# A change to a kernel

A Trainium2 kernel in Tile. Each change is traced through the code before it is run; then its result is given, and at the end why.

## The inputs

From the reference program:

~~~python
D_MODEL = 2048
BATCH = 1
SEQ = 512
DEPTH = 2
DEC_BATCH = 1
DEC_SEQ = 64
PAST_LEN = 128
CHUNK = 64
N_EVEN = (DEPTH + 1) // 2
N_ODD = DEPTH // 2
A_HEADS = 8
A_HEAD_DIM = 128
A_WIDTH = A_HEADS * A_HEAD_DIM
IDX_HEADS = 16
IDX_DIM = 64
IDX_W_SCALE = (IDX_HEADS * IDX_DIM) ** -0.5
TOPK_MAX = 256
A_QBLOCK = 32
N_BUCKETS = 32
MAX_DISTANCE = 128
B_HEAD_DIM = 64
B_WIDTH = D_MODEL
B_HEADS = B_WIDTH // B_HEAD_DIM
B_GROUPS = 4
B_HPG = B_HEADS // B_GROUPS
B_STATE = 128
CONV_W = 4
B_CONV_DIM = B_WIDTH + 2 * B_GROUPS * B_STATE
DT_MIN = 1e-3
DT_MAX = 1e-1
C_HEADS = 16
Q_LORA = 512
KV_LORA = 512
QK_NOPE = 128
QK_ROPE = 64
V_DIM = 128
C_WIDTH = C_HEADS * V_DIM
ROPE_THETA = 10000.0
MLA_SCALE = (QK_NOPE + QK_ROPE) ** -0.5
C_QBLOCK = 128
ALPHA = (2 * DEPTH) ** 0.25
BETA = (8 * DEPTH) ** -0.25
EPS = 1e-5
SPLIT0 = (A_WIDTH, A_WIDTH, A_WIDTH, A_WIDTH, IDX_HEADS * IDX_DIM, IDX_DIM, IDX_HEADS, B_WIDTH, B_CONV_DIM, B_HEADS)
W_IN0 = sum(SPLIT0)
~~~

The reference program's inputs, by name, type and shape:

~~~text
x_prompt: float32 [1, 512, 2048]
x_sample: float32 [1, 64, 2048]
cache_a_k: float32 [1, 1, 128, 8, 128]
cache_a_v: float32 [1, 1, 128, 8, 128]
cache_a_kidx: float32 [1, 1, 128, 64]
state_b_conv: float32 [1, 1, 3, 3072]
state_b_ssm: float32 [1, 1, 32, 64, 128]
cache_c_latent: float32 [1, 1, 128, 512]
cache_c_krope: float32 [1, 1, 128, 64]
t5_bias: float32 [32, 8]
w_in0: float32 [1, 2048, 10352]
w_out0: float32 [1, 3072, 2048]
conv_w: float32 [1, 4, 3072]
conv_b: float32 [1, 3072]
dt_bias: float32 [1, 32]
a_log: float32 [1, 32]
d_skip: float32 [1, 32]
ssm_norm_w: float32 [1, 2048]
ln0_g: float32 [1, 2048]
ln0_b: float32 [1, 2048]
w_in1: float32 [1, 2048, 3136]
q_norm_w: float32 [1, 512]
kv_norm_w: float32 [1, 512]
w_uq: float32 [1, 512, 3072]
w_ukv: float32 [1, 512, 4096]
w_out1: float32 [1, 2048, 2048]
ln1_g: float32 [1, 2048]
ln1_b: float32 [1, 2048]
~~~

## The kernel

This version passes the check below. Parts that the changes do not touch are left out, as marked.

~~~python
import math
from contextlib import ExitStack
import numpy as np
import concourse.bass as bass
import concourse.tile as tile
from concourse import mybir
from concourse._compat import with_exitstack
import concourse._compat as _compat
def _warn_once_fixed(msg, *args, **kwargs):
    kwargs.pop("level", None)
    pass
_compat.warn_once_per_call_stack = _warn_once_fixed
# ... lines 13 to 22 left out
OP = mybir.AluOpType
AX = mybir.AxisListType
PSUM = bass.MemoryType.PSUM
DRAM = bass.MemoryType.DRAM
T = 576
TP = 512
TS = 64
HALF = 288
# ... lines 31 to 45 left out
GC = G_D + 16
# ... lines 47 to 56 left out
def tile_step(ctx, tc, io, units, n_units):
    nc = tc.nc
    V, A, PL, PE, SP = nc.vector, nc.scalar, nc.gpsimd, nc.tensor, nc.sync
    gp = ctx.enter_context(tc.tile_pool(name="gp", bufs=1))
    wp = ctx.enter_context(tc.tile_pool(name="wp", bufs=4))
    xp = ctx.enter_context(tc.tile_pool(name="xp", bufs=1))
    sm = ctx.enter_context(tc.tile_pool(name="sm", bufs=4))
    pp = ctx.enter_context(tc.tile_pool(name="pp", bufs=2, space=PSUM))
    dp = ctx.enter_context(tc.tile_pool(name="dp", bufs=1, space=DRAM))
    mixs = dp.tile([24, 128, T], F32, name="mixs")
    ys = dp.tile([16, 128, T], F32, name="ys")
    gts = dp.tile([16, 128, T], F32, name="gts")
    gsc = dp.tile([8, 128, 640], F32, name="gsc")
# ... lines 70 to 87 stand in the diff
        lo = wp.tile([128, 1024], F32R, name="wlo", tag="wlo")
        parts = [(raw[:, :n], slice(0, n))] if not isinstance(raw, tuple) else [
            (r[:, :512], slice(512 * q, 512 * q + 512)) for q, r in enumerate(raw)]
        for r, c in parts:
            A.copy(hi[:, c], r)
            eng.tensor_sub(lo[:, c], r, hi[:, c].bitcast(F32))
        wts["hi", u], wts["lo", u] = hi, lo
        wts["raw", u] = None
    def w_extra(u, pool):
        w_load(u)
        raw = wts["raw", u]
        hi, lo = (pool.tile([128, 1024], F32R, name=f"x{i}{u}", tag=f"x{i + 2 * (u % 4)}") for i in range(2))
        A.copy(hi, raw)
        V.tensor_sub(lo, raw, hi.bitcast(F32))
# ... lines 102 to 108 stand in the diff
        raw, hi, lo = (wts[a, u] for a in ("raw", "hi", "lo"))
        if load:
            SP.dma_start(raw[:, c], dram_ap(io["wall"], units[u][0] + 256 * q, [[1024, 128], [1, 256]]))
        else:
            A.copy(hi[:, c], raw[:, c])
            V.tensor_sub(lo[:, c], raw[:, c], hi[:, c].bitcast(F32))
    def w_get(u):
        w_split(u)
        w_split(u + 1)
        return wts["hi", u], wts["lo", u]
    def w_ahead(u):
        w_split(u + 2)
        w_load(u + 3)
        w_load(u + 4)
    bg = []
    width = [2]
    def spawn(g):
        bg.append(g)
        return g
    def tick(n=1):
        for _ in range(n):
            for g in list(bg[:width[0]]):
                try:
                    next(g)
                except StopIteration:
                    bg.remove(g)
    def drain():
        while bg:
            tick()
    ucur = [0]
    def take():
        ucur[0] += 1
        return ucur[0] - 1
    def mm3(out, hi, lo, xh, xl, start, stop):
        for a, b, s in ((hi, xh, 0), (hi, xl, 1), (lo, xh, 2)):
            for hf in range(2):
                PE.matmul(out(hf), a, b(hf), start=start and s == 0, stop=stop and s == 2)
    def psd():
        return pp.tile([128, 2, 512], F32, name="pd", tag="d")
    def pss():
        return pp.tile([128, 512], F32, name="ps", tag="s")
    def pst():
        return pp.tile([128, 512], F32, name="pt", tag="t")
    def dense_block(mv, nk, post, m=128, mid=None):
        ps = psd()
        for u8 in range(nk // 8):
            u = take()
            hi, lo = w_get(u)
            if mid is not None and u8 == 1:
                mid()
            for q in range(2):
                for kk in range(4 * q, 4 * q + 4):
                    k = u8 * 8 + kk
                    xh, xl = mv(k)
                    mm3(lambda hf: ps[:m, hf, :HALF], hi[:, kk * 128:kk * 128 + m], lo[:, kk * 128:kk * 128 + m],
                        lambda hf: xh[:, hf * HALF:(hf + 1) * HALF], lambda hf: xl[:, hf * HALF:(hf + 1) * HALF],
                        k == 0, k == nk - 1)
                if q == 0:
                    w_ahead(u)
                else:
                    wts["hi", u] = wts["lo", u] = None
                if not (q == 1 and u8 == nk // 8 - 1):
                    tick()
        post(ps)
        tick()
    def dense_pair(mv, nk, posts, pre=None, every=2):
        pss_ = [psd(), psd()]
        for u8 in range(nk // 8):
            us = [take(), take()]
            ww = []
            for u in us:
                w_split(u)
                ww.append((wts["hi", u], wts["lo", u]))
            w_load(us[1] + 1)
            for kk in range(8):
# ... lines 184 to 186 left out
                xh, xl = mv(k)
                for ps, (hi, lo) in zip(pss_, ww):
                    mm3(lambda hf: ps[:, hf, :HALF], hi[:, kk * 128:kk * 128 + 128], lo[:, kk * 128:kk * 128 + 128],
                        lambda hf: xh[:, hf * HALF:(hf + 1) * HALF], lambda hf: xl[:, hf * HALF:(hf + 1) * HALF],
                        k == 0, k == nk - 1)
                if kk == 0:
                    w_split(us[1] + 1)
                    w_load(us[1] + 2)
                if (kk + 1) % every == 0 and k < nk - 1:
                    tick()
            for u in us:
                wts["hi", u] = wts["lo", u] = None
        for ps, post in zip(pss_, posts):
            post(ps)
            tick()
    def ev(ps):
        return ps[:, :, :HALF]
    def two(ap):
        return ap.rearrange("p (h n) -> p h n", h=2)
    cg = gp.tile([128, GC], F32, name="cg")
    ident = cg[:, G_ID:G_ID + 128]
    onecol = cg[:, G_ONE:G_ONE + 1]
    def stat_rows(srcs, count, ln, c0, n, outs, early=False, fill=()):
        tiles = [(c, min(128, c0 + n - c)) for c in range(c0, c0 + n, 128)]
        w = len(tiles)
        p = pst()
        for j, s in enumerate(srcs):
            for i, (c, m) in enumerate(tiles):
# ... lines 215 to 217 left out
        fill = list(fill)
        st = sm.tile([128, 6, 8], F32, name="st", tag="st", bufs=2)
        ns = len(srcs)
        V.tensor_scalar(st[:, 0:ns, 0:w], p[:, 0:16].rearrange("p (a b) -> p a b", b=8)[:, :ns, 0:w],
                        1.0 / count, None, op0=OP.mult)
        x, r, t = st[:, 5, 0:w], st[:, 3, 0:w], st[:, 4, 0:w]
        mean, nm = st[:, 0, 0:w], st[:, 2, 0:w]
        def spread(v, o):
            p1 = pss()
            p2 = pst() if n > 512 else None
            for i, (c, m) in enumerate(tiles):
                d = p1[:, c - c0:c - c0 + m] if i < 4 else p2[:, :m]
                PE.matmul(d, v[:, i:i + 1].to_broadcast([128, 128]), ident[:, 128 - m:], start=True, stop=True)
            k = min(n, 512)
            A.copy(o[:, c0:c0 + k], p1[:, :k])
            if n > 512:
                V.tensor_copy(o[:, c0 + 512:c0 + n], p2[:, :n - 512])
        if ln:
            V.tensor_scalar(nm, mean, -1.0, None, op0=OP.mult)
            V.tensor_mul(t, mean, mean)
            V.scalar_tensor_tensor(x, st[:, 1, 0:w], EPS, t, op0=OP.add, op1=OP.subtract)
        else:
            V.tensor_scalar(x, mean, EPS, None, op0=OP.add)
        V.tensor_scalar(t.bitcast(I32), x.bitcast(I32), 1, None, op0=OP.logical_shift_right)
        V.tensor_scalar(r.bitcast(I32), t.bitcast(I32), -1, 0x5f3759df, op0=OP.mult, op1=OP.add)
        for _ in range(3):
            V.scalar_tensor_tensor(t, r, -0.5, r, op0=OP.mult, op1=OP.mult)
# ... lines 245 to 249 left out
            V.scalar_tensor_tensor(r, t, 1.5, r, op0=OP.add, op1=OP.mult)
# ... lines 251 to 253 left out
        yield lambda d: [PE.matmul(d[:, c - c0:c - c0 + m], nm[:, i:i + 1].to_broadcast([128, 128]),
                                   ident[:, 128 - m:], start=False, stop=i == w - 1) for i, (c, m) in enumerate(tiles)]
# ... lines 256 to 262 left out
    def softmax_parts(big, npt, qk, vn, vs, out):
        S, PT = {}, {}
        for step in range(7):
# ... lines 266 to 268 left out
            if 0 <= j < 5:
                s = S.pop(j)
                p = pst()
                pt = big.tile([128, 512], F32, name="pt", tag="pt", bufs=npt)
                if j < 4:
                    for k in range(j + 1):
                        PE.transpose(p[:, k * 128:(k + 1) * 128], s[:, k * 128:(k + 1) * 128], ident)
                    A.copy(pt[:, 0:(j + 1) * 128], p[:, 0:(j + 1) * 128])
                else:
                    for a in range(2):
                        PE.transpose(p[:96, 128 * a:128 * a + 128], s[:, 96 * a:96 * a + 96], ident)
                    A.copy(pt[:96, 0:128].rearrange("p (a n) -> p a n", n=64),
# ... lines 281 to 283 left out
            if j >= 0:
                pt = PT.pop(j)
# ... lines 286 to 294 left out
    def normalise(s, n, rows_, nm, scale=1.0, src=None):
        sums = sm.tile([128, 2], F32, name="sums", tag="sums")
        A.activation(s[:rows_, :n], (s if src is None else src)[:rows_, :n], AF.Exp, bias=nm[:rows_], scale=scale,
                     accum_out=sums[:rows_, 0:1])
        V.reciprocal(sums[:rows_, 1:2], sums[:rows_, 0:1])
        V.tensor_scalar(s[:rows_, :n], s[:rows_, :n], sums[:rows_, 1:2], None, op0=OP.mult)
    fpool = [tc.alloc_tile_pool(name="fp", bufs=20)]
    lp = tc.alloc_tile_pool(name="lp", bufs=1, side="right")
    def f():
        return fpool[0].tile([128, 584], F32, name="f", tag="f")
    def fr():
        return fpool[0].tile([128, 584], F32R, name="fr", tag="f")
    xh = [xp.tile([128, T], F32R, name=f"xh{k}") for k in range(16)]
    xl = [xp.tile([128, T], F32R, name=f"xl{k}") for k in range(16)]
    cl = lp.tile([128, LC], F32, name="cl")
    xraw = {}
    def x_load(k):
        if k < 16:
            xraw[k] = f()
            SP.dma_start(xraw[k][:, :T], io["xT"][k])
    def x_split(k):
        r = xraw.pop(k)
        A.copy(xh[k], r[:, :T])
        V.tensor_sub(xl[k], r[:, :T], xh[k].bitcast(F32))
# ... lines 319 to 354 left out
        for src, n in ((ikp, 512), (iks, 192)):
# ... lines 356 to 362 left out
    def small_proj(b):
# ... lines 364 to 382 left out
        A.activation(z, z, AF.Exp, scale=-1.0)
        V.tensor_scalar(w, z, 2.0, None, op0=OP.add)
# ... lines 385 to 390 left out
        V.scalar_tensor_tensor(q, q, 1.0, z, op0=OP.add, op1=OP.mult)
        V.tensor_scalar(w, dtx, 0.0, None, op0=OP.max)
        V.scalar_tensor_tensor(dtn, q, 2.0, w, op0=OP.mult, op1=OP.add)
# ... lines 394 to 410 left out
        for a, m in enumerate((cen, tri)):
            p, p2 = pss(), pst()
# ... lines 413 to 464 left out
    def t5_prep():
# ... lines 466 to 476 left out
        for h in range(8):
            p, p2 = pss(), pst()
# ... lines 479 to 489 left out
    mvx = lambda k: (xh[k], xl[k])
    iqs = {}
    def post_iq(j):
        def post(ps):
            if j == 0:
                for i in (1, 2, 3):
                    W[i] = f()
            X_ = []
            for par in range(2):
                x = lp.tile([128, T], F32R, name="iqx", tag="RG"[par], bufs=2)
                a, b = (slice(0, 64), slice(64, 128))[::1 if par == 0 else -1]
                pv = ps[a, :, :HALF]
                A.copy(two(x[a]), pv)
                V.tensor_sub(two(x[b]), pv, two(x[a].bitcast(F32)))
                X_.append(x)
            spawn(idx_pair(j, X_))
            if j == 7:
                spawn(topk())
# ... lines 508 to 517 left out
    dense_pair(mvx, 16, [post_b0, post_iq(0)], pre=pre_x)
# ... lines 519 to 525 left out
    def post_conv(cb, key):
        def post(ps):
            raw = f()
            PL.memset(raw[:, 0:3], 0.0)
            PL.tensor_scalar(raw[:, 515:518], cl[:, L_ST + 3 * cb:L_ST + 3 * cb + 3], 1.0, None, op0=OP.mult)
            A.copy(raw[:, 3:291], ps[:, 0, 0:288])
            A.copy(raw[:, 291:515], ps[:, 1, 0:224])
            A.copy(raw[:, 518:582], ps[:, 1, 224:288])
            PL.tensor_scalar(bco[:, cb, 0, :], raw[:, 512:515], 1.0, None, op0=OP.mult)
            PL.tensor_scalar(bco[:, cb, 1, :], raw[:, 579:582], 1.0, None, op0=OP.mult)
            acc = f()
            a = acc[:, :579]
            w = lambda j: cw[:, 4 * cb + j:4 * cb + j + 1]
            V.tensor_scalar(a, raw[:, 0:579], w(0), cbias[:, cb:cb + 1], op0=OP.mult, op1=OP.add)
            for j in range(1, 4):
                V.scalar_tensor_tensor(a, raw[:, j:j + 579], w(j), a, op0=OP.mult, op1=OP.add)
            A.activation(raw[:, :579], a, AF.Tanh)
            V.scalar_tensor_tensor(raw[:, :579], raw[:, :579], 1.0, a, op0=OP.add, op1=OP.mult)
            X[key] = raw
# ... lines 545 to 548 left out
    def silu_from(ps, dst=None):
        zh, th = f(), f()
        A.activation(two(zh[:, :T]), ev(ps), AF.Copy, scale=0.5)
        A.activation(th[:, :T], zh[:, :T], AF.Tanh)
        V.scalar_tensor_tensor(zh[:, :T], th[:, :T], 1.0, zh[:, :T], op0=OP.add, op1=OP.mult)
        return zh
    def post_z(key):
        def post(ps):
            X[key] = silu_from(ps)
# ... lines 558 to 560 left out
    def ssd(g):
# ... lines 562 to 567 left out
        p, p2 = pss(), pst()
# ... lines 569 to 578 left out
        p, p2 = pss(), pst()
# ... lines 580 to 634 left out
        for j in range(4):
# ... lines 636 to 678 left out
            t1 = lp.tile([128, 448], F32, name="tmp", tag="tmp", bufs=2)
# ... lines 680 to 696 left out
        rb = f()
# ... lines 698 to 719 left out
    def post_a(kind, h):
        def post(ps):
            if kind == "g":
                ATT["g", h] = silu_from(ps)
                return
            t = f()
            A.copy(two(t[:, :T]), ev(ps))
            ATT[kind, h] = t
            if kind == "k":
                SP.dma_start(fo["ak"][h], t[:, :T])
            if kind == "v":
                SP.dma_start(fo["av"][h], t[:, :T])
        return post
    def attn_a(h, ap_):
# ... lines 734 to 748 left out
        p, p2 = pss(), pst()
# ... lines 750 to 752 left out
        def hl(n, tag, bufs=1):
            return [ap_.tile([128, n], F32R, name=tag, tag=tag + x, bufs=bufs) for x in "hl"]
# ... lines 755 to 785 left out
        for step in range(6):
# ... lines 787 to 789 left out
            if j >= 0:
                s = S.pop(j)
                p = pst()
                if j < 4:
# ... lines 794 to 797 left out
                    src = p[:, 0:128 * (j + 1)].rearrange("p (k n) -> p k n", n=128)
# ... lines 799 to 827 left out
    for kind, h in order[:-1]:
        dense_block(mvx, 16, post_a(kind, h))
        if kind == "v":
            if ap_ is None:
                drain()
                lp.release()
                ap_ = tc.alloc_tile_pool(name="apool", bufs=1, side="right", reuse_waits="tile")
            spawn(attn_a(h, ap_))
    ar = []
    arp = []
# ... lines 838 to 842 left out
    def pre_m(k):
        if k == 16:
            drain()
            for i in W:
                W[i] = None
            ap_.release()
            arp.append(tc.alloc_tile_pool(name="arp", bufs=1, side="right", reuse_waits="tile"))
            ar.extend(arp[0].tile([128, T if a < 8 else 704], F32R, name=f"ar{a}") for a in range(16))
# ... lines 851 to 853 left out
    def m_conv(k):
        m_load(k)
        r = mraw.pop(k)
        h, l = mvm(k)
        A.copy(h[:, :T], r[:, :T])
        V.tensor_sub(l[:, :T], r[:, :T], h[:, :T].bitcast(F32))
    def mvm(k):
        return (xh[k], xl[k]) if k < 16 else (ar[k - 16][:, :T], ar[k - 8][:, :T])
    Y, XR = {}, {}
    S12 = []
    def res_load(o, src, tile_=None):
        if o < 16 and o not in XR:
            XR[o] = f() if tile_ is None else tile_
            SP.dma_start(XR[o][:, :T], src[o])
            if src is ys:
                c = G_LN + 16 + o
                A.activation(XR[o][:, :T], XR[o][:, :T], AF.Identity, bias=cg[:, c:c + 1])
    def post_out(o, src):
        def post(ps, c=slice(0, T), eng=PL):
            if o not in Y:
                res_load(o, src)
                Y[o] = f()
            x, y = XR[o], Y[o]
            n = c.stop - c.start
            v = two if n == T else (lambda ap: ap)
            V.scalar_tensor_tensor(v(y[:, c]), v(x[:, c]), ALPHA, ev(ps) if n == T else ps, op0=OP.mult, op1=OP.add)
            if not S12:
                S12.extend([f(), f()])
                A.copy(S12[0][:, :T], y[:, :T])
                A.activation(S12[1][:, :T], y[:, :T], AF.Square)
            else:
                A.activation(x[:, c], y[:, c], AF.Square)
                eng.tensor_add(S12[0][:, c], S12[0][:, c], y[:, c])
                eng.tensor_add(S12[1][:, c], S12[1][:, c], x[:, c])
            if c.stop == T:
                XR[o] = None
            if 1 < o + 1 < 16:
                res_load(o + 1, src)
        return post
    LNR = []
    o_src = [io["xT"]]
    dense_block(mvx, 16, post_a("g", 7), mid=lambda: [m_conv(k) for k in range(4)])
    dense_pair(mvm, 24, [post_out(0, io["xT"]), post_out(1, io["xT"])], pre=pre_m, every=1)
    for o in range(2, 15):
        dense_block(mvm, 24, post_out(o, io["xT"]))
    ou = [take() for _ in range(3)]
    qu = [take() for _ in range(8)]
    for u in ou + qu[:1]:
        w_split(u)
    w_load(qu[1])
    w_load(qu[2])
    arp.append(tc.alloc_tile_pool(name="lnp", bufs=1, side="right", reuse_waits="tile"))
    LNR.extend(arp[1].tile([128, T], F32, name=f"lnr{j}") for j in range(2))
    cq = []
    with tc.manual_schedule():
        hc = [slice(0, HALF), slice(HALF, T)]
        po = [psd(), psd()]
        o15 = post_out(15, io["xT"])
        def out_half(hf, k0, k1):
            for k in range(k0, k1):
                w = slice(128 * (k % 8), 128 * (k % 8) + 128)
                hi, lo = wts["hi", ou[k // 8]], wts["lo", ou[k // 8]]
                mh, ml = mvm(k)
                for i, (m, x) in enumerate(((hi, mh), (hi, ml), (lo, mh))):
                    PE.matmul(po[hf][:, 0, :HALF], m[:, w], x[:, hc[hf]], start=(k == 0 and i == 0),
                              stop=(k == 23 and i == 2))
        def ext(e, eng):
            u = qu[4 + e]
            w_load(u)
            raw = wts["raw", u]
            for q in range(2):
                h, l, c = ar[4 * e + q][:, :512], ar[4 * e + 2 + q][:, :512], slice(512 * q, 512 * q + 512)
                A.copy(h, raw[:, c])
                eng.tensor_sub(l, raw[:, c], h.bitcast(F32))
            wts["raw", u] = None
            if e < 2:
                w_load(u + 2)
        def sub(o, hf):
            y = Y[o][:, hc[hf]]
            PL.tensor_add(y, y, LNR[1][:, hc[hf]])
        def scale(o, hf):
            y, c = Y[o][:, hc[hf]], G_LN + o
            V.scalar_tensor_tensor(y, y, cg[:, c:c + 1], LNR[0][:, hc[hf]], op0=OP.mult, op1=OP.mult)
            A.activation(xh[o][:, hc[hf]], y, AF.Identity, bias=cg[:, c + 16:c + 17])
        def rest(o, hf):
            c = G_LN + 16 + o
            V.scalar_tensor_tensor(xl[o][:, hc[hf]], Y[o][:, hc[hf]], cg[:, c:c + 1], xh[o][:, hc[hf]].bitcast(F32),
                                   op0=OP.add, op1=OP.subtract)
            if hf == 1:
                SP.dma_start(ys[o], Y[o][:, :T])
        def tiles_(o0, o1, hf, between={}):
            for o in range(o0, o1):
                scale(o, hf)
# ... lines 947 to 951 left out
        def release(us):
            for u in us:
                wts["hi", u] = wts["lo", u] = None
        LAG = 2
        pq = [psd(), psd()]
        def quad(s0, s1):
            for s in range(s0, s1):
                hf, i = divmod(s, 16 + LAG)
                for p in range(2):
# ... lines 961 to 963 left out
                    for b in (2 * p, 2 * p + 1):
                        out = pq[p][:, b % 2, :HALF]
                        if k < 8:
                            w = slice(128 * k, 128 * k + 128)
                            hi, lo = wts["hi", qu[b]][:, w], wts["lo", qu[b]][:, w]
                        else:
                            q, w = (k - 8) // 4, slice(128 * (k % 4), 128 * (k % 4) + 128)
                            hi, lo = ar[4 * b + q][:, w], ar[4 * b + 2 + q][:, w]
                        for j, (m, x) in enumerate(((hi, xh[k]), (hi, xl[k]), (lo, xh[k]))):
                            PE.matmul(out, m, x[:, hc[hf]], start=(k == 0 and j == 0), stop=(k == 15 and j == 2))
                    if k == 15:
                        for b in (2 * p, 2 * p + 1):
                            if hf == 0:
                                cq.append(f())
                            A.copy(cq[b][:, hc[hf]], pq[p][:, b % 2, :HALF])
        out_half(0, 0, 24)
        o15(po[0][:, 0, :HALF], hc[0], V)
        st = stat_rows(S12, 2048, True, 0, HALF, LNR, early=True)
# ... lines 982 to 985 left out
        w_split(qu[1])
        w_load(qu[3])
# ... lines 988 to 995 left out
        w_split(qu[2])
        w_load(qu[4])
# ... lines 998 to 1000 left out
        w_split(qu[3], PL)
        w_load(qu[5])
        sub(7, 0)
        o15(po[1][:, 0, :HALF], hc[1], PL)
        release(ou)
        fill = [lambda: scale(8, 0), lambda: scale(9, 0), lambda: rest(8, 0), lambda: scale(10, 0),
                lambda: rest(9, 0), lambda: scale(11, 0), lambda: rest(10, 0), lambda: rest(11, 0)]
        st = stat_rows(S12, 2048, True, HALF, HALF, LNR, early=True, fill=fill)
# ... lines 1009 to 1011 left out
        ext(0, PL)
# ... lines 1013 to 1027 left out
        w_load(nu)
        w_load(nu + 1)
        quad(9, 11)
        next(st)
        for o in range(16):
            sub(o, 1)
        quad(11, 12)
        tiles_(12, 16, 0)
        quad(12, 15)
        tiles_(0, 4, 1)
        quad(15, 20)
        for a in range(4, 16, 2):
            tiles_(a, a + 2, 1)
            quad(16 + a, 18 + a)
        release(qu[:4])
        w_split(nu)
# ... lines 1044 to 1070 stand in the diff
        rg = stat_rows([s], 512, False, 0, T, [rb])
        next(rg)
        yield
# ... lines 1074 to 1095 stand in the diff
            A.dma_start(dst[b + 32:b + 64, :T], src[b:b + 32, :T])
    ropet = []
    def rope_load():
        for a in range(2):
            ropet.append(f())
            SP.dma_start(ropet[a][:, :T], io["rope"][:, a])
    def rope(t, sw, n):
        PL.tensor_mul(sw[:n, :T], sw[:n, :T], ropet[1][:n, :T])
        V.tensor_mul(t[:n, :T], t[:n, :T], ropet[0][:n, :T])
        V.tensor_add(t[:n, :T], t[:n, :T], sw[:n, :T])
    def post_kr(ps):
        t, sw = f(), f()
        A.copy(two(t[:64, :T]), ev(ps)[:64])
        swap_halves(sw, t, 64)
        spawn(finish_kr(t, sw))
    def finish_kr(t, sw):
        yield
        rope(t, sw, 64)
# ... lines 1114 to 1133 stand in the diff
    def half_unit(ps, hi, lo, base, mh, ml, n):
        for k in range(4):
            w = slice(base + 128 * k, base + 128 * k + 128)
            mm3(lambda hf: ps[:, hf, :n], hi[:, w], lo[:, w],
                lambda hf: mh[k][:, hf * n:(hf + 1) * n], lambda hf: ml[k][:, hf * n:(hf + 1) * n], k == 0, k == 3)
            if k == 1:
                tick()
    for p_ in range(8):
        if p_ % 2 == 0:
            u = take()
            hi, lo = w_get(u)
        ps = psd()
        half_unit(ps, hi, lo, 512 * (p_ % 2), cqh, cql, HALF)
# ... lines 1147 to 1149 left out
        A.copy(two(t[:, :T]), ev(ps))
# ... lines 1151 to 1154 left out
        tick()
    finish_qr(7, *turn)
    drain()
    ropet.clear()
    fpool[0].release()
    cp = tc.alloc_tile_pool(name="cp", bufs=2, reuse_waits="tile")
# ... lines 1161 to 1164 left out
    for d0, n, src in ((0, 512, krs[:, 0:512]), (512, 128, io["krp"]), (640, 64, krs[:, 512:576])):
        r = cp.tile([128, 512], F32, name="s", tag="s", bufs=2)
        SP.dma_start(r[0:64, :n], src)
        SP.dma_start(r[64:128, :n], src)
        A.copy(krh[:, d0:d0 + n], r[:, :n])
        V.tensor_sub(krl[:, d0:d0 + n], r[:, :n], krh[:, d0:d0 + n].bitcast(F32))
    def attn_c(h, knh, knl, qr, vn):
        par = h % 2
        vc = slice(128 * par, 128 * par + 128)
        g = cp.tile([128, T], F32, name="gate", tag="gate", bufs=1)
        SP.dma_start(g, gts[h])
        def qk(i):
# ... lines 1177 to 1179 left out
            qs, ks = slice(q0, q0 + r), slice(k0, k0 + n)
            PE.matmul(p[:r, :n], xh[h][:, qs], knh[:, ks], start=True, stop=False)
            PE.matmul(p[:r, :n], xh[h][:, qs], knl[:, ks], start=False, stop=False)
            PE.matmul(p[:r, :n], xl[h][:, qs], knh[:, ks], start=False, stop=False)
            PE.matmul(p[:r, :n], qr[:, qs], krh[:, ks], start=False, stop=False)
            PE.matmul(p[:r, :n], qr[:, qs], krl[:, ks], start=False, stop=True)
            if i < 4:
                V.memset(p[0:64, 128 * i + 64:128 * i + 128], NEG)
            nm = sm.tile([128, 2], F32, name="nmc", tag="nmc")
            V.tensor_reduce(nm[:r, 0:1], p[:r, :n], axis=AX.X, op=OP.max)
            V.tensor_scalar(nm[:r, 1:2], nm[:r, 0:1], -C_SCALE, None, op0=OP.mult)
            s = cp.tile([128, 512], F32, name="s", tag="s", bufs=2)
            normalise(s, n, r, nm[:, 1:2], scale=C_SCALE, src=p)
# ... lines 1193 to 1199 stand in the diff
                done[h] = 1
        for _ in softmax_parts(cp, 2, qk, lambda kt: vn[:, kt, vc],
                               lambda a: vn[:96, 4 + a, vc], out):
            yield
    def need(h):
        while h >= 0 and h not in done:
            tick()
    width[0] = 1
    for pr_ in range(8):
        u = take()
        hi, lo = w_get(u)
        for par in range(2):
            h = 2 * pr_ + par
            ps = psd()
            half_unit(ps, hi, lo, 512 * par, cqh, cql, HALF)
            A.copy(two(xh[h]), ev(ps))
            V.tensor_sub(two(xl[h]), ev(ps), two(xh[h].bitcast(F32)))
            if par == 0:
                w_ahead(u)
            tick()
# ... lines 1220 to 1222 left out
        for par in range(2):
            x = cp.tile([128, T], F32R, name="qrx", tag="qrx", bufs=4)
            a, b = (slice(0, 64), slice(64, 128))[::1 if par == 0 else -1]
            A.copy(x[a], t[a])
            V.tensor_sub(x[b], t[a], x[a].bitcast(F32))
            qrx.append(x)
        u = take()
        hi, lo = w_get(u)
        kns = []
        for par in range(2):
            ps = psd()
            half_unit(ps, hi, lo, 512 * par, lah, lal, 352)
# ... lines 1235 to 1237 left out
            A.copy(two(kh), ps[:, :, :352])
            V.tensor_sub(two(kl), ps[:, :, :352], two(kh.bitcast(F32)))
            kns.append((kh, kl))
            if par == 0:
                w_ahead(u)
            tick()
        u = take()
        hi, lo = w_get(u)
        need(2 * pr_ - 3)
        vn = cp.tile([128, 6, 256], F32, name="vn", tag="vn", bufs=2)
        for tt in range(3):
            ps = psd()
            for hf in range(2):
                c0, m = tok[2 * tt + hf]
                for k in range(4):
                    w = slice(256 * k, 256 * k + 256)
                    for s, (a, b) in enumerate(((lah, hi), (lal, hi), (lah, lo))):
# ... lines 1255 to 1258 left out
                if hf == 0:
                    tick()
            m = tok[2 * tt][1]
            A.copy(vn[:m, 2 * tt:2 * tt + 2], ps[:m, :, :256])
            tick()
        for par in range(2):
            spawn(attn_c(2 * pr_ + par, *kns[par], qrx[par], vn))
    def pre_o(k):
        need(k)
        if k == 15:
            drain()
            cp.release()
# ... lines 1271 to 1277 stand in the diff
    dense_pair(mvx, 16, [post_out(0, ys), post_out(1, ys)], pre=pre_o, every=1)
    for o in range(2, 12):
        dense_block(mvx, 16, post_out(o, ys))
        if o >= 8:
            w_extra(n_units - 12 + o, tp)
    us = []
    for b in range(4):
        us.append([take(), take()])
        for u in us[b]:
            w_split(u)
        res_load(12 + b, ys)
    LNR.extend(tp.tile([128, T], F32, name=f"lnr{j}") for j in range(2))
    with tc.manual_schedule():
        pb = [psd(), psd()]
        cut = 320
        hc = [slice(0, cut), slice(cut, T)]
        hn = [cut, T - cut]
        bank = [[pb[b % 2][:, b // 2, :n] for b in range(4)] for n in hn]
        posts = [post_out(12 + b, ys) for b in range(4)]
        def half(b, hf, k0=0, k1=16):
            c = hc[hf]
            for k in range(k0, k1):
                w = slice(128 * (k % 8), 128 * (k % 8) + 128)
                hi, lo = wts["hi", us[b][k // 8]], wts["lo", us[b][k // 8]]
                for i, (m, x) in enumerate(((hi, xh[k]), (hi, xl[k]), (lo, xh[k]))):
                    PE.matmul(bank[hf][b], m[:, w], x[:, c], start=(k == 0 and i == 0), stop=(k == 15 and i == 2))
        def sums(b, hf, eng):
            posts[b](bank[hf][b], hc[hf], eng)
        def fin(o, hf, eng):
# ... lines 1307 to 1309 left out
            if eng is A:
                A.activation(d, y, AF.Identity, scale=cg[:, j:j + 1], bias=cg[:, j + 16:j + 17])
            else:
                eng.tensor_scalar(d, y, cg[:, j:j + 1], cg[:, j + 16:j + 17], op0=OP.mult, op1=OP.add)
            if hf == 0:
                SP.dma_start(fo["y"][o, :, hc[0]], y)
            elif o == p:
                src = Y[p][:, cut - n:T].rearrange("p (a n) -> p a n", n=n)
                SP.dma_start(fo["y"][o - 1:o + 1, :, hc[1]].rearrange("a p n -> p a n"), src)
        def norm0(o):
            y = Y[o][:, hc[0]]
            eng = PL if o % 3 == 2 else V
# ... lines 1322 to 1353 left out
        def on_bank(i):
            PE.matmul(bank[1][i], ident, Y[on_pe[i]][:, c], start=True, stop=False)
            minus(bank[1][i])
# ... lines 1357 to 1360 left out
        for o in on_pl:
            PL.tensor_add(Y[o][:, c], Y[o][:, c], LNR[1][:, c])
        for o in range(16):
# ... lines 1364 to 1366 left out
            V.tensor_mul(y, bank[1][on_pe.index(o)] if o in on_pe else y, LNR[0][:, c])
            fin(o, 1, PL if o in (9, 12, 14) else A)
    fpool[0].release()
    tp.release()
# ... lines 1371 to 1373 left out
def _blk(w, cols):
    b = w[:, cols]
    if b.shape[1] < 128:
        b = np.concatenate([b, np.zeros((b.shape[0], 128 - b.shape[1]), b.dtype)], axis=1)
    return b.reshape(-1, 128, 128)
def _units_of(b):
    return [b[8 * i:8 * i + 8].transpose(1, 0, 2).reshape(128, 1024) for i in range(b.shape[0] // 8)]
def _pack_weights(w_in0, w_out0, w_in1, w_uq, w_ukv, w_out1):
    c = _COLS0
    r = lambda a, n=128: list(range(a, a + n))
    units = []
    def pair(b1, b2):
        for a, b in zip(_units_of(b1), _units_of(b2)):
            units.extend((a, b))
    b0 = _blk(w_in0, r(c["ik"], 64) + r(c["dt"], 32) + r(c["iw"], 16))
    pair(b0, _blk(w_in0, r(c["iq"])))
    for j in range(1, 8):
        units.extend(_units_of(_blk(w_in0, r(c["iq"] + 128 * j))))
    for g in range(4):
        xs = [c["x"] + 2048 + 128 * g, c["x"] + 2560 + 128 * g]
        xs += [c["x"] + 512 * g + 128 * j for j in range(4)] + [c["z"] + 512 * g + 128 * j for j in range(4)]
        for o in xs:
            units.extend(_units_of(_blk(w_in0, r(o))))
    order = []
    for h in range(7):
        order += [("q", h), ("k", h), ("v", h), ("g", h)]
    order = order[:-1] + [("q", 7), ("k", 7), ("v", 7), ("g", 6), ("g", 7)]
    for kind, h in order:
        units.extend(_units_of(_blk(w_in0, r(c[kind] + 128 * h))))
    wo = np.concatenate([w_out0[1024:], w_out0[:1024]], axis=0)
# ... lines 1404 to 1416 stand in the diff
        units.append(np.concatenate(qr[p:p + 2], axis=1))
    for p in range(8):
        hs = (2 * p, 2 * p + 1)
        units.append(np.concatenate([half(w_uq, r(192 * h)) for h in hs], axis=1))
        units.append(np.concatenate([half(w_ukv, r(256 * h)) for h in hs], axis=1))
        units.append(half(w_ukv, sum((r(256 * h + 128) for h in hs), [])))
    pair(_blk(w_out1, r(0)), _blk(w_out1, r(128)))
    for o in range(2, 16):
        units.extend(_units_of(_blk(w_out1, r(128 * o))))
    table, off = [], 0
    for u in units:
        table.append((off, u.shape[1]))
        off += u.size
    return np.concatenate([u.reshape(-1) for u in units]), table
# ... lines 1431 to 1434 left out
def _layout(i):
# ... lines 1436 to 1439 left out
    wall, table = _pack_weights(i["w_in0"][0], i["w_out0"][0], i["w_in1"][0], i["w_uq"][0], i["w_ukv"][0],
# ... lines 1441 to 1447 left out
    a["cg"] = np.concatenate([ident, vis, np.ones((128, 128), f32), col(i["ln0_g"][0]), col(i["ln0_b"][0]),
# ... lines 1449 to 1465 left out
    a["latp"] = i["cache_c_latent"][0, 0].T.reshape(4, 128, 128)
# ... lines 1467 to 1482 left out
    vp, vs = both(r["av"], (8, 128))
    ip, is_ = both(r["kidx"], (64,))
    bc = c(r["bconv"].transpose(2, 3, 1, 0)).reshape(2, 3, 3072)
    sm = c(r["ssm"].transpose(0, 2, 1)).reshape(2, 32, 64, 128)
    lp, ls = both(r["lat"], (512,))
    rp, rs = both(r["krope"], (64,))
    n = lambda a: a[None, None]
    return (yp[None], ys[None], n(kp), n(ks), n(vp), n(vs), n(ip), n(is_), n(bc[0]), n(bc[1]), n(sm[0]), n(sm[1]),
            n(lp), n(ls), n(rp), n(rs))
def kernel(**inputs):
    import concourse.bacc as _bacc
    import concourse.tile as _tile
# ... lines 1495 to 1501 stand in the diff
    with _tile.TileContext(nc, schedule_with_timeline_sim=True) as tc:
        tile_step(tc, io, table, len(table))
    r = _run(nc, [{f"in_{k}": v for k, v in arrays.items()}], core_ids=[0])
    return _unlayout({k: np.asarray(r.results[0][f"out_{k}"]) for k in _OUTS})
~~~

## The check

Each version is built for the chip and then run in the instruction-level simulator with its race detector on. The run must end, and the outputs must be finite and agree with the reference within bounds. A version can fail by a data race, a semaphore race, a deadlock, NaN or inf, wrong values, a read of memory that it has not written, or a refusal by the build. The simulator fills memory that was never written with NaN and refuses most reads of bytes that still belong to an earlier tile. Tile gives a tile its slot at its first write; tiles of one tag take their slots in the order in which the code first writes them, while other ready work may be reordered; a deadlock over slots is found when the kernel is built.

## Change 1, to the kernel above

~~~diff
--- before.py
+++ after.py
@@ -70,18 +70,31 @@
     rows = dp.tile([2, 32, T], F32, name="rows")
     krs = dp.tile([64, T], F32, name="krs")
     qrs = dp.tile([8, 128, T], F32, name="qrs")
+    qraw = dp.tile([4, 128, T], F32, name="qraw")
+    lats = dp.tile([4, 128, T], F32, name="lats")
     wts = {}
     def w_load(u):
         if u >= n_units or ("raw", u) in wts:
             return
         off, n = units[u]
-        raw = wp.tile([128, 1024], F32, name="wraw", tag="wraw", bufs=2)
+        raw = wraw()
         SP.dma_start(raw[:, :n], dram_ap(io["wall"], off, [[n, 128], [1, n]]))
         wts["raw", u] = raw
+    def wraw():
+        return wp.tile([128, 1024], F32, name="wraw", tag="wraw", bufs=5)
+    whole = set()
+    def w_pieces(raw):
+        hi = wp.tile([128, 1024], F32R, name="whi", tag="whi")
+        lo = wp.tile([128, 1024], F32R, name="wlo", tag="wlo")
+        A.copy(hi, raw)
+        V.tensor_sub(lo, raw, hi.bitcast(F32))
+        return hi, lo
     def w_split(u, eng=V):
         if u >= n_units or ("hi", u) in wts:
             return
         w_load(u)
+        if u in whole:
+            return
         n = units[u][1]
         raw = wts["raw", u]
         hi = wp.tile([128, 1024], F32R, name="whi", tag="whi")
@@ -102,7 +115,7 @@
         wts["hi", u], wts["lo", u], wts["raw", u] = hi, lo, None
     def w_part(u, q, load):
         if ("raw", u) not in wts:
-            wts["raw", u] = wp.tile([128, 1024], F32, name="wraw", tag="wraw", bufs=2)
+            wts["raw", u] = wraw()
             wts["hi", u] = wp.tile([128, 1024], F32R, name="whi", tag="whi")
             wts["lo", u] = wp.tile([128, 1024], F32R, name="wlo", tag="wlo")
         c = slice(256 * q, 256 * q + 256)
@@ -1044,27 +1057,35 @@
         w_split(nu + 1)
         w_load(nu + 2)
         quad(32, 36)
-    CQ = {("q", j): cq[j] for j in range(4)}
+    CQ = list(cq)
+    cq.clear()
     S12.clear()
     Y.clear()
     LNR.clear()
-    arp.pop().release()
-    def post_c(kind, j):
+    while arp:
+        arp.pop().release()
+    ra = tc.alloc_tile_pool(name="ra", bufs=1, side="right", reuse_waits="tile")
+    cqh, cql = ([ra.tile([128, T], F32R, name=f"cq{x}{j}") for j in range(4)] for x in "hl")
+    def post_q(j):
         def post(ps):
             t = f()
             A.copy(two(t[:, :T]), ev(ps))
-            CQ[kind, j] = t
-            if j == 3:
-                spawn(c_norm(kind))
+            SP.dma_start(qraw[j], t[:, :T])
         return post
     def c_norm(kind):
-        ts_ = [CQ.pop((kind, j)) for j in range(4)]
+        def raw(j):
+            if kind == "kv":
+                return CQ[j]
+            t = f()
+            SP.dma_start(t[:, :T], qraw[j])
+            return t
         s = f()
-        A.activation(s[:, :T], ts_[0][:, :T], AF.Square)
+        A.activation(s[:, :T], raw(0)[:, :T], AF.Square)
         for j in range(1, 4):
             q = f()
-            A.activation(q[:, :T], ts_[j][:, :T], AF.Square)
+            A.activation(q[:, :T], raw(j)[:, :T], AF.Square)
             PL.tensor_add(s[:, :T], s[:, :T], q[:, :T])
+        del q
         yield
         yield
         rb = f()
@@ -1074,22 +1095,18 @@
         next(rg)
         yield
         for j in range(4):
-            t = ts_[j]
+            t = raw(j)
             c = (G_QN if kind == "q" else G_KVN) + j
             V.scalar_tensor_tensor(t[:, :T], t[:, :T], cg[:, c:c + 1], rb[:, :T], op0=OP.mult, op1=OP.mult)
             if kind == "q":
-                h, l = ar[j], ar[4 + j]
-                A.copy(h[:, :T], t[:, :T])
-                V.tensor_sub(l[:, :T], t[:, :T], h[:, :T].bitcast(F32))
+                A.copy(cqh[j], t[:, :T])
+                V.tensor_sub(cql[j], t[:, :T], cqh[j].bitcast(F32))
             else:
                 SP.dma_start(fo["lat"][j], t[:, :T])
-                h, l = ar[8 + j], ar[12 + j]
-                p = f()
-                SP.dma_start(p[:, 0:128], io["latp"][j])
-                for d0, d1, src in ((0, 512, t[:, 0:512]), (640, 704, t[:, 512:576]), (512, 640, p[:, 0:128])):
-                    A.copy(h[:, d0:d1], src)
-                    V.tensor_sub(l[:, d0:d1], src, h[:, d0:d1].bitcast(F32))
-            yield
+                SP.dma_start(lats[j], t[:, :T])
+            yield
+        if kind == "kv":
+            CQ.clear()
     def swap_halves(dst, src, n):
         for b in range(0, n, 64):
             A.dma_start(dst[b:b + 32, :T], src[b + 32:b + 64, :T])
@@ -1114,20 +1131,156 @@
         SP.dma_start(fo["krope"], t[:64, :T])
         SP.dma_start(krs, t[:64, :T])
         yield
-    def post_gate(j):
-        def post(ps):
-            g = silu_from(ps)
-            SP.dma_start(gts[j], g[:, :T])
-        return post
-    spawn(c_norm("q"))
-    for j in range(4):
-        if j == 3:
-            rope_load()
-        dense_block(mvx, 16, post_c("kv", j))
+    L_, R_ = slice(0, HALF), slice(HALF, T)
+    TT = {}
+    T1 = []
+    def sums_x(gt):
+        for k in range(8):
+            a, b = f(), f()
+            PL.tensor_add(a[:, :T], xh[k].bitcast(F32), xl[k].bitcast(F32))
+            PL.tensor_add(b[:, :T], xh[k + 8].bitcast(F32), xl[k + 8].bitcast(F32))
+            yield
+            if k % 2 == 0:
+                T1.append(f())
+            t1 = T1[k // 2][:, HALF * (k % 2):HALF * (k % 2) + HALF]
+            V.tensor_sub(t1, a[:, L_], a[:, R_])
+            V.tensor_sub(a[:, R_], a[:, R_], b[:, R_])
+            V.scalar_tensor_tensor(b[:, R_], t1, -1.0, b[:, R_], op0=OP.mult, op1=OP.subtract)
+            V.tensor_add(b[:, L_], b[:, L_], b[:, R_])
+            for n_, src in ((3, a[:, R_]), (2, b[:, R_]), (4, b[:, L_])):
+                h, l = (gt.tile([128, HALF], F32R, name=f"T{n_}{x}{k}") for x in "hl")
+                A.copy(h, src)
+                V.tensor_sub(l, src, h.bitcast(F32))
+                TT[n_, k] = h, l
+            yield
+    def place_t1(k):
+        t1 = T1[k // 2][:, HALF * (k % 2):HALF * (k % 2) + HALF]
+        A.copy(xh[k][:, R_], t1)
+        V.tensor_sub(xl[k][:, R_], t1, xh[k][:, R_].bitcast(F32))
+    X7 = [lambda k: (xh[k][:, L_], xl[k][:, L_]), lambda k: TT[3, k], lambda k: TT[2, k],
+          lambda k: (xh[k + 8][:, L_], xl[k + 8][:, L_]), lambda k: (xh[k][:, R_], xl[k][:, R_]),
+          lambda k: TT[4, k], lambda k: (xh[k + 8][:, R_], xl[k + 8][:, R_])]
+    def gates(n):
+        u0 = ucur[0]
+        W7, S1 = {}, {}
+        raw = lambda i, j: wts["raw", u0 + 4 * i + j]
+        def free(i, j):
+            wts["raw", u0 + 4 * i + j] = None
+        def weights(m):
+            i, s = divmod(m, 7)
+            if i >= n:
+                w_split(u0 + 4 * n + s)
+                return
+            a21, a11, a22, a12 = (raw(i, j) for j in range(4))
+            if s == 0:
+                S1[i] = wraw()
+                W7[m] = w_pieces(a11)
+                PL.tensor_add(S1[i], a21, a22)
+                PL.tensor_add(a21, a21, a11)
+            elif s == 1:
+                W7[m] = w_pieces(a21)
+                free(i, 0)
+            elif s == 2:
+                V.tensor_add(a11, S1[i], a11)
+                W7[m] = w_pieces(a11)
+            elif s == 3:
+                W7[m] = w_pieces(a12)
+                V.tensor_add(a12, a12, a11)
+                free(i, 1)
+            elif s == 4:
+                W7[m] = w_pieces(S1.pop(i))
+            elif s == 5:
+                W7[m] = w_pieces(a22)
+                free(i, 2)
+            else:
+                W7[m] = w_pieces(a12)
+                free(i, 3)
+        late = []
+        for m in range(7 * n):
+            i, s = divmod(m, 7)
+            if m == 0:
+                weights(0)
+                weights(1)
+            for at, j in ((0, 0), (2, 1), (4, 2), (5, 3)):
+                if s == at:
+                    w_load(u0 + 4 * (i + 1) + j)
+            weights(m + 2)
+            if s == 0:
+                p1, p2 = psd(), psd()
+                a, b, c, d = (p[:, h, :HALF] for p in (p1, p2) for h in range(2))
+                z0, z1 = f(), f()
+            if i == 0 and s < 2:
+                for k in range(4):
+                    place_t1(4 * s + k)
+                if s == 1:
+                    T1.clear()
+                    spawn(c_norm("q"))
+            if s == 3:
+                for o, z in late:
+                    SP.dma_start(gts[o], z[:, :T])
+                late.clear()
+            hi, lo = W7.pop(m)
+            bank = (a, d, a, b, c, d, c)[s]
+            for k in range(8):
+                w = slice(128 * k, 128 * k + 128)
+                h, l = X7[s](k)
+                for j, (m_, x) in enumerate(((hi[:, w], h), (hi[:, w], l), (lo[:, w], h))):
+                    PE.matmul(bank, m_, x, start=s in (0, 1, 3, 4) and k + j == 0, stop=k == 7 and j == 2,
+                              skip_group_check=True)
+            if s == 0:
+                A.copy(z0[:, L_], a)
+            elif s == 2:
+                A.copy(z0[:, R_], a)
+                V.tensor_sub(z1[:, R_], d, z0[:, R_])
+            elif s == 3:
+                V.tensor_add(z0[:, L_], z0[:, L_], b)
+            elif s == 4:
+                V.tensor_sub(z1[:, R_], z1[:, R_], c)
+            elif s == 5:
+                V.tensor_sub(z1[:, L_], d, z0[:, R_])
+            elif s == 6:
+                V.tensor_add(z0[:, R_], z0[:, R_], c)
+            if s in (5, 6):
+                o, z = ((2 * i + 1, z1), (2 * i, z0))[s - 5]
+                th = f()
+                A.activation(th[:, :T], z[:, :T], AF.Tanh, scale=0.5)
+                V.scalar_tensor_tensor(z[:, :T], th[:, :T], 1.0, z[:, :T], op0=OP.add, op1=OP.mult)
+                late.append((o, z))
+            tick()
+        for o, z in late:
+            SP.dma_start(gts[o], z[:, :T])
+        ucur[0] += 4 * n
+    spawn(c_norm("kv"))
+    rope_load()
     dense_block(mvx, 16, post_kr, m=64)
-    for j in range(16):
-        dense_block(mvx, 16, post_gate(j))
-    cqh, cql, lah, lal = ar[0:4], ar[4:8], ar[8:12], ar[12:16]
+    dense_block(mvx, 16, post_q(0))
+    drain()
+    ropet.clear()
+    fpool[0].release()
+    fpool[0] = tc.alloc_tile_pool(name="fs", bufs=10, reuse_waits="tile")
+    gt = tc.alloc_tile_pool(name="gt", bufs=1, side="right", reuse_waits="tile")
+    spawn(sums_x(gt))
+    whole.update(range(ucur[0] + 6, ucur[0] + 6 + 32))
+    for j in range(1, 4):
+        dense_block(mvx, 16, post_q(j))
+    while len(TT) < 24:
+        tick()
+    gates(8)
+    gt.release()
+    rope_load()
+    rl = tc.alloc_tile_pool(name="rl", bufs=1, side="right", reuse_waits="tile")
+    lah, lal = ([rl.tile([128, 704], F32R, name=f"la{x}{j}") for j in range(4)] for x in "hl")
+    def lat_split():
+        for j in range(4):
+            t, p = f(), f()
+            SP.dma_start(t[:, :T], lats[j])
+            SP.dma_start(p[:, 0:128], io["latp"][j])
+            yield
+            h, l = lah[j], lal[j]
+            for d0, d1, src in ((0, 512, t[:, 0:512]), (640, 704, t[:, 512:576]), (512, 640, p[:, 0:128])):
+                A.copy(h[:, d0:d1], src)
+                V.tensor_sub(l[:, d0:d1], src, h[:, d0:d1].bitcast(F32))
+    spawn(lat_split())
     def finish_qr(p_, t, sw):
         rope(t, sw, 128)
         SP.dma_start(qrs[p_], t[:, :T])
@@ -1193,7 +1346,7 @@
             return s
         def out(j, o):
             c = slice(128 * j, 128 * j + 128) if j < 4 else slice(512, 576)
-            V.tensor_mul(g[:, c], o, g[:, c])
+            V.scalar_tensor_tensor(g[:, c], o, 0.5, g[:, c], op0=OP.mult, op1=OP.mult)
             if j == 4:
                 A.copy(xh[h], g)
                 V.tensor_sub(xl[h], g, xh[h].bitcast(F32))
@@ -1271,7 +1424,8 @@
             fpool[0] = tc.alloc_tile_pool(name="fq", bufs=22, reuse_waits="tile")
     XR.clear()
     o_src[0] = ys
-    arp[0].release()
+    rl.release()
+    ra.release()
     tp = tc.alloc_tile_pool(name="tp", bufs=1, side="right", reuse_waits="tile")
     for o in range(2):
         res_load(o, ys, tp.tile([128, 1024], F32, name=f"xr{o}", tag=f"x{o}"))
@@ -1404,13 +1558,14 @@
     pair(_blk(wo, r(0)), _blk(wo, r(128)))
     for o in range(2, 16):
         units.extend(_units_of(_blk(wo, r(128 * o))))
-    four = [_units_of(_blk(w_in1, r(128 * o))) for o in range(4)]
+    four = [_units_of(_blk(w_in1, r(128 * o))) for o in range(4, 8)]
     units.extend(four[o][a] for a in range(2) for o in range(4))
-    for o in range(4, 8):
+    units.extend(_units_of(_blk(w_in1, r(1024, 64))))
+    for o in range(4):
         units.extend(_units_of(_blk(w_in1, r(128 * o))))
-    units.extend(_units_of(_blk(w_in1, r(1024, 64))))
-    for o in range(16):
-        units.extend(_units_of(_blk(w_in1, r(1088 + 128 * o))))
+    for o in range(0, 16, 2):
+        (a11, a12), (a21, a22) = (_units_of(_blk(w_in1, r(1088 + 128 * (o + e)))) for e in range(2))
+        units.extend((a21, a11, a22, a12))
     half = lambda w, cols: w[:, cols].reshape(4, 128, -1).transpose(1, 0, 2).reshape(128, -1)
     qr = [half(w_uq, sum((r(192 * h + 128, 64) for h in (2 * p, 2 * p + 1)), [])) for p in range(8)]
     for p in range(0, 8, 2):
@@ -1495,7 +1650,7 @@
     from concourse import mybir as _mybir
     from concourse.bass_utils import run_bass_kernel_spmd as _run
     arrays, table = _layout({k: np.asarray(v) for k, v in inputs.items()})
-    nc = _bacc.Bacc("TRN2", target_bir_lowering=False, num_devices=1)
+    nc = _bacc.Bacc("TRN2", target_bir_lowering=False, num_devices=1, dynamic_dma_scratch_size=1024)
     io = {k: nc.dram_tensor(f"in_{k}", v.shape, _mybir.dt.from_np(v.dtype), kind="ExternalInput").ap()
           for k, v in arrays.items()}
     io["o"] = {k: nc.dram_tensor(f"out_{k}", s, F32, kind="ExternalOutput").ap() for k, s in _OUTS.items()}
~~~

### Trace

1. Hunks, in order.
   - DRAM tiles `qraw` and `lats` are added. `wraw` goes from 2 to 5 buffers. `whole` and `w_pieces` are new.
   - `w_part` allocates through `wraw()`.
   - The kv raw tiles are now `cq`. Both `arp` pools are released and `ra` holds `cqh`/`cql`. `post_q` stores to `qraw`, and `c_norm` reloads q from it and spills kv to `lats`.
   - `sums_x`, `place_t1`, `gates` and `lat_split` are new, with pools `fs` (10), `gt` and `rl`.
   - The gate multiply gains a factor 0.5.
   - Pool releases become `rl` then `ra`. Weight packing is reordered. The DMA scratch becomes 1024.

2. Packing against consumption. `four` now packs w_in1 blocks 4..7, so the four `cq` tiles are the kv latents, which `spawn(c_norm("kv"))` takes. Next come block 1024 (64 wide, padded) for `post_kr`, blocks 0..3 for `post_q`, then 8 groups `(a21, a11, a22, a12)`. After `post_q(0)`, six q units remain, so `range(ucur[0] + 6, ucur[0] + 6 + 32)` names exactly the gate units. `post_q(0)` looks ahead only to unit e-3 (e = first gate unit), so no gate unit was split before it entered `whole`. The orders agree.

3. Are all four raw gate pieces loaded before `weights(0)`? In `post_q(3)`, at u=e-2 `w_ahead` does `w_split(e)` (a load only), `w_load(e+1)`, `w_load(e+2)`. At u=e-1 it loads e+3. All four exist.

4. `wraw` slots. At m=0 there are four raws, and `S1[0]` makes five. `weights(1)` frees a21, leaving four. Middle block: s=0 loads a21' (5); s=1 frees a11 (4); s=2 loads a11' (5), then S1 goes (4); s=3 frees a22 (3); s=4 loads a22' (4) and frees a12 (3); s=5 loads a12' (4) and makes S1' (5); s=6 frees a21' (4). It never exceeds 5. Last block: the loads are units u0+32..35, and `weights(56)`, `weights(57)` call `w_split(u0+32)` and `(u0+33)`, the first qr pieces. `ucur[0] += 4 * n` then makes `take()` return u0+32.
   For `whi`: pieces m-1, m, m+1, m+2 are four in four slots, and m-1's matmuls precede everything that waits. No cycle over slots appears.

5. In-place weight arithmetic. s=0: `W7[m] = w_pieces(a11)` reads the original a11; S1=a21+a22; a21 becomes a21+a11. s=2: a11 becomes S1+a11. s=3: pieces of the original a12 precede `V.tensor_add(a12, a12, a11)`, which gives a12+a21+a22+a11. s=4: S1. s=5: a22. s=6: the new a12. Each read precedes its overwrite.

6. Input sums. With x11, x12 the halves of k and x21, x22 those of k+8: t1=x11-x12. a.R=x12-x22 (T3). b.R=-t1-x22=x12-x11-x22 (T2). b.L=x21+T2 (T4). `t1` reads x12 before a.R is overwritten, and a.R reads x22 before b.R is.

7. Do the plus signs give the right product? Write S=a21+a22. Bank a after s=2 is a11x11+(S+a11)(x12-x11-x22), call it U. Bank d after s=1 is (a21+a11)(x12-x22).
   - z0.L = a11x11+a12x21: correct.
   - z0.R = U + S(x11-x12) + (a12+a11+S)x22 = a11x12+a12x22: correct.
   - z1.R = d - U - S(x11-x12): the a11 terms cancel, leaving a21x12-a21x22+Sx22 = a21x12+a22x22: correct.
   - z1.L = d + a22T4 - U = a21x11+a22x21: correct.
   Rows: z0 goes to gate 2i and z1 to 2i+1, matching `o + e`. The signs hold.

8. PSUM groups. a, b, c, d are four separate 2 KiB banks of two `psd` tiles. Starts occur at s=0 (a), 1 (d), 3 (b), 4 (c); s=2, 5, 6 accumulate without start. The Trainium skill's PSUM page says a first matmul clears bits over its whole bank only, and bits otherwise stay set. No start hits a between s=0 and 2, d between 1 and 5, or c between 4 and 6. The mid-group reads (a at s=0, `z1[:, R_]` from d at s=2, c at s=4) precede the next writes, and Tile orders those. `psd` has two buffers and nothing spawned here uses tag d. Each V instruction has one PSUM input; PL touches SBUF only.

9. Overwriting xh. `place_t1` writes R of xh[0..7] during m=0,1. All q blocks and `sums_x` come before (`while len(TT) < 24`). s=0 reads only L; s=4 reads R as t1; s=6 reads xh[k+8] R, untouched. Later `A.copy(two(xh[h]), ev(ps))` rewrites each whole tile, and the residual comes from `ys`.

10. Moved data. `qraw[j]` is stored by `post_q` before `c_norm("q")` is spawned at m=1. `lats[j]` is stored by kv `c_norm`, finished at `drain()`, before `lat_split` reads it. Both are tracked DRAM tiles. `lah` columns 0:512, 512:640 and 640:704 are all written, and `drain()` before the heads finishes `lat_split`. `ropet` is cleared before `fp` goes and loaded again after `gates`.

11. Gate scale. z(tanh(z/2)+1) is twice silu, and `scalar_tensor_tensor(..., o, 0.5, g, ...)` halves it. `late` is flushed at s=3 and at the end, so every `gts[o]` is written.

12. `fs` slots. Around m=1 T1 (4) is dropped before `c_norm("q")`. In steady state z0, z1, two late tiles, th and about four of `c_norm` make nine. In the qr loop rope takes 2, `lat_split` 2 and two rounds of t, sw 4. Ten suffice.

13. Space in bytes during `gates`: wp 13×4096=53,248; xp 32×2304=73,728; fs 10×2336=23,360; ra 8×2304=18,432; gt 48×1152=55,296. The sum is 224,064. The SBUF page gives 229,376 active, less a scratch now 1024: 228,352 if the argument counts bytes per partition. That leaves 4,288 for `cg` and `sm`. Printed parts: ident, ones, 64 norm columns, 8 for QN/KVN and 16 for D give 344 columns, 1,376 bytes. `st` takes 384, with small `sums` and `nmc`. The width of `vis` and the rest of `sm` are left out. A 128-column `vis` adds 512 and fits. The earlier layout at `lnp` summed to 206,976 against about 208 KiB, bounding cg+sm only by about 5,900, so this stays the one open margin. Elsewhere wp grows 12,288 while scratch returns 15,360.

14. Pool order. Right side: ra, gt, release gt, rl, release rl, release ra; last in, first out. Left side: fp then fs, each on top when released. New overlapping pools carry `reuse_waits="tile"`.

15. Weighing. No ordering, arithmetic or slot fault was found. The riskiest new access is the accumulation into a, c and d after a mid-group read, closed as far as cleared bits go by the separate banks and by `start=s in (0, 1, 3, 4)`. The residual risk is the tight SBUF sum in step 13, which would be a build refusal. The forecast is a pass.

Verdict before the run: it passes the check (chance of passing: 77 in 100).

### Result

The version passed the check. It also gave the right result on a Trainium2 chip.

## Why change 1 passed

A near version deadlocked:

~~~text
DeadlockException: Deadlock detected!
Tile wraw_17459 (needed by I-17464, InstTensorTensor from kernel.py::1169) is waiting for a slot of tag 'wraw' (without tag= or offset=, a tile's tag is its name) of pool 'wp' (bufs=5); all of that tag's slots are held by wraw_17107, wraw_17182, wraw_17254, wraw_17325, wraw_17457.
If the tiles on a line above must be live at the same time, raise bufs= for their tag or give some of them another tag.
  line 1644, in kernel: with _tile.TileContext(nc, schedule_with_timeline_sim=True) as tc:
~~~

From that version to this one (the hunks that bear on the fault; 5 others are left out):

~~~diff
--- before.py
+++ after.py
@@ -1158,4 +1165,6 @@
         W7, S1 = {}, {}
         raw = lambda i, j: wts["raw", u0 + 4 * i + j]
+        def free(i, j):
+            wts["raw", u0 + 4 * i + j] = None
         def weights(m):
             i, s = divmod(m, 7)
@@ -1171,5 +1180,5 @@
             elif s == 1:
                 W7[m] = w_pieces(a21)
-                wts["raw", u0 + 4 * i] = None
+                free(i, 0)
             elif s == 2:
                 V.tensor_add(a11, S1[i], a11)
@@ -1178,19 +1187,22 @@
                 W7[m] = w_pieces(a12)
                 V.tensor_add(a12, a12, a11)
+                free(i, 1)
             elif s == 4:
                 W7[m] = w_pieces(S1.pop(i))
             elif s == 5:
                 W7[m] = w_pieces(a22)
+                free(i, 2)
             else:
                 W7[m] = w_pieces(a12)
+                free(i, 3)
         late = []
         for m in range(7 * n):
             i, s = divmod(m, 7)
+            if m == 0:
+                weights(0)
+                weights(1)
             for at, j in ((0, 0), (2, 1), (4, 2), (5, 3)):
                 if s == at:
                     w_load(u0 + 4 * (i + 1) + j)
-            if m == 0:
-                weights(0)
-                weights(1)
             weights(m + 2)
             if s == 0:
~~~

The easiest place to break was the five-slot tag `wraw` at `m == 0`, where the four raws of block 0 are already held. The passing code runs `weights(0)` and `weights(1)` before the `w_load(u0 + 4 * (i + 1) + j)` loop. `S1[0]` then takes the fifth slot at its first write, `w_pieces(a21)` is the last use of the a21 tile, and the load of u0+4 takes the slot that a21 leaves.

In the near version the loop stood first. The load of u0+4 took the fifth slot and S1 asked for a sixth. The message names an `InstTensorTensor` waiting on `wraw` with five holders. Counting back from `elif s == 1` in the near diff, it is `PL.tensor_add(S1[i], a21, a22)`; it is block 0's, since S1[0] already asks for a sixth slot there and tiles of one tag are first written in code order. No slot can return: that add itself reads a21 and a22, a11 and a12 later take in S1's result (`V.tensor_add(a11, S1[i], a11)`, then `V.tensor_add(a12, a12, a11)`), and the u0+4 tile serves block 1.

The deciding rule comes from the stated checker rules: tiles of one tag are first written in code order. The bound of five is in the code and the message.

The near version also lacked `free(i, 1)`, `free(i, 2)` and `free(i, 3)`. Those lines come after the blocked add, so its message does not test them; the reorder alone was not run. In later blocks the last uses in `weights`, of a21 at s=1, a11 at s=3, S1 at s=4, a22 at s=5 and a12 at s=6, keep the count at five or fewer.

The trace in hindsight. Step 4 decided it: the recount gives 4 raws plus S1 = 5, then 4 after a21, 5 after the next load, and peaks of 5 in a middle block at s=0, s=2 and s=5. It did not say that placing the two `weights` calls before the load loop is what makes the first trip fit, and step 15 named the PSUM accumulation as the riskiest access instead.

Step 13's sums recount to 224,064 and 4,288; the widths of `vis` and the rest of `sm` were left out, so that fit was a guess which the successful build settles. Step 12's `fs` count used "about four" and a qr loop partly left out; the build settles slot sufficiency there too. The chip's right result is reported separately from the simulator pass.

To carry over. When a loop prefetches into a tag that also holds a scratch tile, count the slots in code order on the first trip, and check that the prefetch cannot take the slot whose scratch tile must be written before any other slot can be freed.
